# Sample chunk phase: state-update matmuls widened to all 128 partitions, with the spread operands and masked operands moved to new places in SBUF

A Trainium2 kernel in raw Bass, reviewed for correctness before it was run.

## The reference

~~~python
import math
import jax, jax.numpy as jnp
from jax import lax
import numpy as np
D_MODEL = 1024
BATCH = 1
SEQ = 512
DEPTH = 2
DEC_BATCH = 8
DEC_SEQ = 4
PAST_LEN = 4096
PAGE_SIZE = 128
ML_HEADS = 4
ML_DK = 64
ML_DV = 64
ML_W = ML_HEADS * ML_DV
GD_HEADS = 4
GD_DK = 128
GD_DV = 128
GD_KW = GD_HEADS * GD_DK
GD_VW = GD_HEADS * GD_DV
GD_CONV = 4
GD_CONV_CH = 2 * GD_KW + GD_VW
HG_HEADS = 4
HG_DK = 64
HG_DV = 64
HG_W = HG_HEADS * HG_DV
MIX_W = ML_W + GD_VW + HG_W
D_FF = -(-8 * D_MODEL // (3 * 256)) * 256
CHUNK = 64
EPS = 1e-6
NEG = -1e30
IN_SIZES = (ML_HEADS * ML_DK, ML_HEADS * ML_DK, ML_W, ML_W, ML_HEADS, ML_HEADS,
            GD_KW, GD_KW, GD_VW, GD_VW, GD_HEADS, GD_HEADS,
            HG_HEADS * HG_DK, HG_HEADS * HG_DK, HG_W, HG_W)
IN_WIDTH = sum(IN_SIZES)
kernel_name = 'hymba_style_mlstm_gdn_hgrn2_step'
def _split_points():
    pts, acc = [], 0
    for s in IN_SIZES[:-1]:
        acc += s
        pts.append(acc)
    return pts
def _rmsnorm(x, w):
    xf = x.astype(jnp.float32)
    return xf * lax.rsqrt(jnp.mean(xf * xf, axis=-1, keepdims=True) + EPS) * w.astype(jnp.float32)
def _head_norm(o, w):
    return o * lax.rsqrt(jnp.mean(o * o, axis=-1, keepdims=True) + EPS) * w.astype(jnp.float32)
def _l2norm(x):
    return x * lax.rsqrt(jnp.sum(x * x, axis=-1, keepdims=True) + EPS)
def _heads(a, h):
    b, t, _ = a.shape
    return jnp.transpose(a.reshape(b, t, h, -1), (0, 2, 1, 3))
def _merge(a):
    b, h, t, d = a.shape
    return jnp.transpose(a, (0, 2, 1, 3)).reshape(b, t, h * d)
def _chunk_len(t):
    return CHUNK if t % CHUNK == 0 else t
def _to_chunks(a, L):
    b, h, t = a.shape[:3]
    return jnp.moveaxis(a.reshape((b, h, t // L, L) + a.shape[3:]), 2, 0)
def _from_chunks(a):
    a = jnp.moveaxis(a, 0, 2)
    b, h, nc, L, d = a.shape
    return a.reshape(b, h, nc * L, d)
def _masked_exp(mask, logw):
    return jnp.where(mask, jnp.exp(jnp.where(mask, logw, 0.0)), 0.0)
def _mlstm_scan(q, k, v, logi, logf, C0, n0, m0):
    L = _chunk_len(q.shape[2])
    causal = jnp.tril(jnp.ones((L, L), bool))
    def step(carry, inp):
        C, n, m = carry
        qc, kc, vc, li, lf = inp
        b = jnp.cumsum(lf, axis=-1)
        inter = b + m[..., None]
        draw = b[..., :, None] - b[..., None, :] + li[..., None, :]
        mt = jnp.maximum(inter, jnp.max(jnp.where(causal, draw, NEG), axis=-1))
        w_inter = jnp.exp(inter - mt)
        qk = jnp.einsum('bhtd,bhsd->bhts', qc, kc) * _masked_exp(causal, draw - mt[..., None])
        num = w_inter[..., None] * jnp.einsum('bhtd,bhde->bhte', qc, C) + jnp.einsum('bhts,bhse->bhte', qk, vc)
        den = w_inter * jnp.einsum('bhtd,bhd->bht', qc, n) + jnp.sum(qk, axis=-1)
        h = num / jnp.maximum(jnp.abs(den), jnp.exp(-mt))[..., None]
        m_new = mt[..., -1]
        bl = b[..., -1]
        w_c = jnp.exp(bl + m - m_new)
        ks = kc * jnp.exp(bl[..., None] - b + li - m_new[..., None])[..., None]
        C_new = w_c[..., None, None] * C + jnp.einsum('bhsd,bhse->bhde', ks, vc)
        n_new = w_c[..., None] * n + jnp.sum(ks, axis=2)
        return (C_new, n_new, m_new), h
    xs = tuple(_to_chunks(a, L) for a in (q, k, v, logi, logf))
    (C, n, m), h = lax.scan(step, (C0, n0, m0), xs)
    return _from_chunks(h), C, n, m
def _gdn_scan(q, k, v, g, beta, S0):
    L = _chunk_len(q.shape[2])
    incl = jnp.tril(jnp.ones((L, L), bool))
    strict = jnp.tril(jnp.ones((L, L), bool), -1)
    eye = jnp.eye(L, dtype=jnp.float32)
    def step(S, inp):
        qc, kc, vc, gc, bc = inp
        d = jnp.cumsum(gc, axis=-1)
        gam = _masked_exp(incl, d[..., :, None] - d[..., None, :])
        a = jnp.where(strict, bc[..., :, None] * jnp.einsum('bhtd,bhsd->bhts', kc, kc) * gam, 0.0)
        rhs = jnp.concatenate([vc * bc[..., None], kc * (bc * jnp.exp(d))[..., None]], axis=-1)
        sol = lax.linalg.triangular_solve(a + eye, rhs, left_side=True, lower=True)
        w_v, w_k = sol[..., :GD_DV], sol[..., GD_DV:]
        u = w_v - jnp.einsum('bhld,bhde->bhle', w_k, S)
        attn = jnp.einsum('bhtd,bhsd->bhts', qc, kc) * gam
        o = jnp.einsum('bhtd,bhde->bhte', qc * jnp.exp(d)[..., None], S) + jnp.einsum('bhts,bhse->bhte', attn, u)
        dl = d[..., -1]
        S_new = jnp.exp(dl)[..., None, None] * S + jnp.einsum(
            'bhsd,bhse->bhde', kc * jnp.exp(dl[..., None] - d)[..., None], u)
        return S_new, o
    xs = tuple(_to_chunks(a, L) for a in (q, k, v, g, beta))
    S, o = lax.scan(step, S0, xs)
    return _from_chunks(o), S
def _hgrn_scan(q, logf, k, i, S0):
    L = _chunk_len(q.shape[2])
    incl = jnp.tril(jnp.ones((L, L), bool))[:, :, None]
    def step(S, inp):
        qc, lfc, kc, ic = inp
        bc = jnp.cumsum(lfc, axis=2)
        dec = _masked_exp(incl, bc[:, :, :, None, :] - bc[:, :, None, :, :])
        attn = jnp.einsum('bhtc,bhsc,bhtsc->bhts', qc, kc, dec)
        o = jnp.einsum('bhtc,bhce->bhte', qc * jnp.exp(bc), S) + jnp.einsum('bhts,bhse->bhte', attn, ic)
        bl = bc[:, :, -1]
        S_new = jnp.exp(bl)[..., None] * S + jnp.einsum('bhsc,bhse->bhce', kc * jnp.exp(bl[:, :, None] - bc), ic)
        return S_new, o
    xs = tuple(_to_chunks(a, L) for a in (q, logf, k, i))
    S, o = lax.scan(step, S0, xs)
    return _from_chunks(o), S
def _block(x, C0, n0, m0, S_gd0, buf0, S_hg0, lb, norm1_w, w_in, ml_i_bias, ml_f_bias, ml_norm_w,
           gd_conv_w, gd_A_log, gd_dt_bias, gd_norm_w, hg_norm_w, w_out, norm2_w, w_gate_up, w_down):
    f32 = jnp.float32
    dt = x.dtype
    T = x.shape[1]
    h = _rmsnorm(x, norm1_w).astype(dt)
    proj = jnp.einsum('btd,de->bte', h, w_in).astype(f32)
    (ml_q, ml_k, ml_v, ml_o, ml_i, ml_f,
     gd_q, gd_k, gd_v, gd_g, gd_a, gd_b,
     hg_q, hg_f, hg_i, hg_g) = jnp.split(proj, _split_points(), axis=-1)
    q = _heads(ml_q, ML_HEADS)
    k = _heads(ml_k, ML_HEADS) * (ML_DK ** -0.5)
    v = _heads(ml_v, ML_HEADS)
    logi = jnp.swapaxes(ml_i + ml_i_bias.astype(f32), 1, 2)
    logf = jnp.swapaxes(jax.nn.log_sigmoid(ml_f + ml_f_bias.astype(f32)), 1, 2)
    h_ml, C, n, m = _mlstm_scan(q, k, v, logi, logf, C0.astype(f32), n0.astype(f32), m0.astype(f32))
    h_ml = jax.nn.sigmoid(_heads(ml_o, ML_HEADS)) * h_ml
    y_ml = _merge(_head_norm(h_ml, ml_norm_w))
    conv_in = jnp.concatenate([gd_q, gd_k, gd_v], axis=-1)
    full = jnp.concatenate([buf0.astype(f32), conv_in], axis=1)
    cw = gd_conv_w.astype(f32)
    conv = jax.nn.silu(sum(full[:, j:j + T] * cw[j] for j in range(GD_CONV)))
    new_buf = full[:, T:]
    cq, ck, cv = jnp.split(conv, [GD_KW, 2 * GD_KW], axis=-1)
    q = _l2norm(_heads(cq, GD_HEADS)) * (GD_DK ** -0.5)
    k = _l2norm(_heads(ck, GD_HEADS))
    v = _heads(cv, GD_HEADS)
    g = -jnp.exp(gd_A_log.astype(f32)) * jax.nn.softplus(gd_a + gd_dt_bias.astype(f32))
    beta = jax.nn.sigmoid(gd_b)
    o_gd, S_gd = _gdn_scan(q, k, v, jnp.swapaxes(g, 1, 2), jnp.swapaxes(beta, 1, 2), S_gd0.astype(f32))
    y_gd = _merge(_head_norm(o_gd, gd_norm_w) * jax.nn.silu(_heads(gd_g, GD_HEADS)))
    lbh = lb.reshape(HG_HEADS, 1, HG_DK)
    z = _heads(hg_f, HG_HEADS)
    sz = jax.nn.sigmoid(z)
    logf_hg = jnp.log(lbh + (1.0 - lbh) * sz)
    k_hg = (1.0 - lbh) * (1.0 - sz)
    q_hg = jax.nn.silu(_heads(hg_q, HG_HEADS))
    i_hg = _heads(hg_i, HG_HEADS)
    o_hg, S_hg = _hgrn_scan(q_hg, logf_hg, k_hg, i_hg, S_hg0.astype(f32))
    y_hg = _merge(_head_norm(o_hg, hg_norm_w) * jax.nn.silu(_heads(hg_g, HG_HEADS)))
    mix = jnp.concatenate([y_ml, y_gd, y_hg], axis=-1).astype(dt)
    x = x + jnp.einsum('bte,ed->btd', mix, w_out)
    h2 = _rmsnorm(x, norm2_w).astype(dt)
    gate, up = jnp.split(jnp.einsum('btd,df->btf', h2, w_gate_up), 2, axis=-1)
    x = x + jnp.einsum('btf,fd->btd', jax.nn.silu(gate) * up, w_down)
    return x, C, n, m, S_gd, new_buf, S_hg
def _trunk(x, states, lb, weights, final_norm_w):
    C, n, m, S_gd, buf, S_hg = states
    (norm1_w, w_in, ml_i_bias, ml_f_bias, ml_norm_w, gd_conv_w, gd_A_log, gd_dt_bias, gd_norm_w,
     hg_norm_w, w_out, norm2_w, w_gate_up, w_down) = weights
    outs = []
    for l in range(DEPTH):
        x, *new = _block(x, C[l], n[l], m[l], S_gd[l], buf[l], S_hg[l], lb[l], norm1_w[l], w_in[l],
                         ml_i_bias[l], ml_f_bias[l], ml_norm_w[l], gd_conv_w[l], gd_A_log[l], gd_dt_bias[l],
                         gd_norm_w[l], hg_norm_w[l], w_out[l], norm2_w[l], w_gate_up[l], w_down[l])
        outs.append(new)
    y = _rmsnorm(x, final_norm_w).astype(x.dtype)
    st = [jnp.stack([o[i] for o in outs]).astype(x.dtype) for i in range(6)]
    return (y, *st)
def setup_inputs(seed: int = 0) -> dict:
    key = jax.random.key(seed)
    ks = jax.random.split(key, 24)
    f32 = jnp.float32
    def nrm(k, shape, scale):
        return jax.random.normal(k, shape, f32) * scale
    dt = jnp.exp(jax.random.uniform(ks[14], (DEPTH, GD_HEADS), f32, math.log(1e-3), math.log(0.1)))
    return {
        'x_prompt': nrm(ks[0], (BATCH, SEQ, D_MODEL), 1.0),
        'x_sample': nrm(ks[1], (DEC_BATCH, DEC_SEQ, D_MODEL), 1.0),
        'state_mlstm_C': nrm(ks[2], (DEPTH, DEC_BATCH, ML_HEADS, ML_DK, ML_DV), 0.1),
        'state_mlstm_n': jnp.abs(nrm(ks[3], (DEPTH, DEC_BATCH, ML_HEADS, ML_DK), 0.1)),
        'state_mlstm_m': nrm(ks[4], (DEPTH, DEC_BATCH, ML_HEADS), 0.5),
        'state_gdn_S': nrm(ks[5], (DEPTH, DEC_BATCH, GD_HEADS, GD_DK, GD_DV), 0.1),
        'state_gdn_conv': nrm(ks[6], (DEPTH, DEC_BATCH, GD_CONV - 1, GD_CONV_CH), 1.0),
        'state_hgrn_S': nrm(ks[7], (DEPTH, DEC_BATCH, HG_HEADS, HG_DK, HG_DV), 0.3),
        'norm1_w': 1.0 + nrm(ks[8], (DEPTH, D_MODEL), 0.02),
        'w_in': nrm(ks[9], (DEPTH, D_MODEL, IN_WIDTH), D_MODEL ** -0.5),
        'ml_i_bias': nrm(ks[10], (DEPTH, ML_HEADS), 0.1),
        'ml_f_bias': 3.0 + 3.0 * jax.random.uniform(ks[11], (DEPTH, ML_HEADS), f32),
        'ml_norm_w': 1.0 + nrm(ks[12], (DEPTH, ML_DV), 0.02),
        'gd_conv_w': nrm(ks[13], (DEPTH, GD_CONV, GD_CONV_CH), GD_CONV ** -0.5),
        'gd_A_log': jnp.log(jax.random.uniform(ks[15], (DEPTH, GD_HEADS), f32, 1.0, 16.0)),
        'gd_dt_bias': dt + jnp.log(-jnp.expm1(-dt)),
        'gd_norm_w': 1.0 + nrm(ks[16], (DEPTH, GD_DV), 0.02),
        'hg_lower_bounds': nrm(ks[17], (DEPTH, HG_HEADS * HG_DK), 0.1),
        'hg_norm_w': 1.0 + nrm(ks[18], (DEPTH, HG_DV), 0.02),
        'w_out': nrm(ks[19], (DEPTH, MIX_W, D_MODEL), MIX_W ** -0.5),
        'norm2_w': 1.0 + nrm(ks[20], (DEPTH, D_MODEL), 0.02),
        'w_gate_up': nrm(ks[21], (DEPTH, D_MODEL, 2 * D_FF), D_MODEL ** -0.5),
        'w_down': nrm(ks[22], (DEPTH, D_FF, D_MODEL), D_FF ** -0.5),
        'final_norm_w': 1.0 + nrm(ks[23], (D_MODEL,), 0.02),
    }
def reference(x_prompt, x_sample, state_mlstm_C, state_mlstm_n, state_mlstm_m, state_gdn_S, state_gdn_conv,
              state_hgrn_S, norm1_w, w_in, ml_i_bias, ml_f_bias, ml_norm_w, gd_conv_w, gd_A_log, gd_dt_bias,
              gd_norm_w, hg_lower_bounds, hg_norm_w, w_out, norm2_w, w_gate_up, w_down, final_norm_w):
    f32 = jnp.float32
    probs = jax.nn.softmax(hg_lower_bounds.astype(f32), axis=0)
    lb = jnp.cumsum(probs, axis=0) - probs[0]
    weights = (norm1_w, w_in, ml_i_bias, ml_f_bias, ml_norm_w, gd_conv_w, gd_A_log, gd_dt_bias, gd_norm_w,
               hg_norm_w, w_out, norm2_w, w_gate_up, w_down)
    B = x_prompt.shape[0]
    zero_states = (jnp.zeros((DEPTH, B, ML_HEADS, ML_DK, ML_DV), f32),
                   jnp.zeros((DEPTH, B, ML_HEADS, ML_DK), f32),
                   jnp.zeros((DEPTH, B, ML_HEADS), f32),
                   jnp.zeros((DEPTH, B, GD_HEADS, GD_DK, GD_DV), f32),
                   jnp.zeros((DEPTH, B, GD_CONV - 1, GD_CONV_CH), f32),
                   jnp.zeros((DEPTH, B, HG_HEADS, HG_DK, HG_DV), f32))
    y_prompt, p_C, p_n, p_m, p_S, p_conv, p_H = _trunk(x_prompt, zero_states, lb, weights, final_norm_w)
    sample_states = (state_mlstm_C, state_mlstm_n, state_mlstm_m, state_gdn_S, state_gdn_conv, state_hgrn_S)
    y_sample, s_C, s_n, s_m, s_S, s_conv, s_H = _trunk(x_sample, sample_states, lb, weights, final_norm_w)
    return (y_prompt, y_sample, p_C, p_n, p_m, p_S, p_conv, p_H, s_C, s_n, s_m, s_S, s_conv, s_H)
_drawn_inputs = setup_inputs
def setup_inputs(seed=0):
    import zlib
    import numpy as np
    out = dict(_drawn_inputs(seed))
    spreads = {}
    factors = {'ml_norm_w': 13.414,
     'gd_norm_w': 12.957,
     'hg_norm_w': 7.52,
     'norm2_w': 2.942,
     'final_norm_w': 8.462}
    for name, (base, spread) in spreads.items():
        noise = np.random.default_rng([zlib.crc32(name.encode()), seed]).standard_normal(out[name].shape)
        drawn = base * np.exp(spread * noise) if base else spread * noise
        out[name] = __import__('jax').numpy.asarray(drawn.astype(out[name].dtype))
    for name, factor in factors.items():
        out[name] = (out[name] * factor).astype(out[name].dtype)
    return out
~~~

## The kernel before

This version passed the check below.

Parts that the change does not touch are left out, as marked.

~~~python
from contextlib import ExitStack, contextmanager
import numpy as np
import concourse.bass as bass
from concourse import mybir
F32 = mybir.dt.float32
F32R = mybir.dt.float32r
U32 = mybir.dt.uint32
ALU = mybir.AluOpType
ACT = mybir.ActivationFunctionType
AX = mybir.AxisListType
P = 128
D, SEQ, DEPTH, NSEQ, DSEQ = 1024, 512, 2, 8, 4
SAMP = NSEQ * DSEQ
TOK = SEQ + SAMP
HALF = TOK // 2
NT = SEQ // P + 1
H = 4
DKM, DKG, DKH = 64, 128, 64
CONV = 4
GT = 3 * H * DKG // P
KT = D // P
FF = 2816
FT = FF // P
MIX = H * (DKM + DKG + DKH)
EPS = 1e-6
LEVELS = 7
TINY = 2.0 ** -63
NEVER = -1e4
ML_QK, ML_VO, GD_QKV, GD_G, HG_QF, HG_IG = 0, 512, 1032, 2568, 3088, 3600
GROUP = 520
# ... lines 31 to 33 left out
LI, LF, GG, BETA = 0, 4, 8, 12
ARENA = 21240
SLOTS = 11
SEM0 = 110
EXP_LN = "natural_log_exp_and_others"
# ... lines 39 to 64 left out
class Signals:
    def __init__(self, nc):
        self.nc, self.named = nc, {}
    def __getitem__(self, name):
        if name not in self.named:
            self.named[name] = self.nc.alloc_semaphore(name, num=SEM0 + len(self.named))
        return self.named[name]
@contextmanager
def phase(nc):
# ... lines 74 to 76 left out
    for s in sig.named.values():
        nc.release_semaphore(s)
# ... lines 79 to 83 left out
class Memory:
    def __init__(self, nc, stack, const_at, n_const):
# ... lines 86 to 88 left out
        self.all = stack.enter_context(nc.sbuf_tensor("sbuf", [P, self.arena], F32))
        self.area, self.tensors = None, 0
        self.top = 0
        self.bank = [stack.enter_context(nc.psum_tensor(f"bank{i}", [P, 512], F32)) for i in range(8)]
# ... lines 93 to 127 left out
    def tensor(self, shape, dtype):
        self.tensors += 1
        with self.nc.sbuf_tensor(f"arena{self.tensors}", [P] + list(shape), dtype) as t:
            yield t
    @contextmanager
    def open_area(self):
# ... lines 134 to 136 left out
        self.area = None
    def view(self, at, *shape):
        n = int(np.prod(shape))
        ap = self.all[:, at:at + n] if at < self.arena else self.area[:, at - self.arena:at - self.arena + n]
# ... lines 141 to 265 left out
HALF_OF = (slice(0, HALF), slice(HALF, TOK))
# ... lines 267 to 326 left out
def input_phase(nc, m, d, l):
# ... lines 328 to 342 left out
    OLD = NSEQ * (CONV - 1)
    NF = 5
    FLAT = ((1, GD_G, 520), (0, ML_VO, 520), (2, HG_IG, 512))
    widths = [512] * NF + [w for _, _, w in FLAT]
    PER = 5
    parts = ExitStack()
    FIRST = 4 * NF
# ... lines 350 to 623 left out
def prep_phase(nc, m, d, l):
# ... lines 625 to 631 left out
    with phase(nc) as (sig, block):
# ... lines 633 to 657 left out
        def _(dve):
# ... lines 659 to 674 left out
            for i in range(1, NT, 2):
                dve.wait_ge(sig["gates_silu"], 1)
                g = m.tokp[:, i, 2, OG2:OG2 + H * DKH].rearrange("p (h n) -> p h n", h=H)
                dve.tensor_tensor(g, g, bc(rows["hgw"].unsqueeze(1), P, H, DKH), ALU.mult)
            dve.wait_ge(sig["decay_rates"], 1)
            dve.tensor_scalar(rows["negA"], rows["negA"], -1.0, None, ALU.mult).then_inc(sig["rates_negated"], 1)
# ... lines 681 to 688 left out
        def _(act):
            g2 = m.tokp[:, :, 2, OG2:OG2 + H * DKH]
            act.activation(g2, g2, ACT.Silu).then_inc(sig["gates_silu"], 1)
            act.activation(m.gates[:, :, BETA:BETA + 4], m.tokp[:, :, 1, B1:B1 + 4], ACT.Sigmoid)
# ... lines 693 to 698 left out
def sample_states(m):
    m.top = m.gdF_at
    st = {"S_gd": m.take(H, NSEQ, DKG), "C_ml": m.take(2, NSEQ, DKM + 1), "S_hg": m.take(2, NSEQ, DKH),
          "m_ml": m.take(NSEQ, H).rearrange("p b h -> p h b")}
    st["n_rows"] = m.take(P)
    assert m.top <= m.gdC_at
    return st
def load_states(sp, m, d, l, st, sig):
# ... lines 707 to 720 left out
STORES = 16 * (4 * H + 1)
# ... lines 722 to 737 left out
HALVES = tuple((odd, slice(64 * odd, 64 * odd + 64)) for odd in range(2))
def chunk_phase(nc, m, st, nseq, c, d=None, l=None, prompt=None):
    sample = c is None
    L = DSEQ if sample else P
    T = nseq * L
    nl = 2 if sample else LEVELS
    W = H * T
# ... lines 745 to 748 left out
    ident = m.c("ident", T)[:, 0:T]
    ones = m.c("ones")
    rows = layer_rows(m)
    def low(lv):
        return m.c(f"low{lv}", T)[:, 0:T]
    def up(lv):
        return m.c(f"up{lv}", T)[:, 0:T]
    def heads(ap, n=None):
        return ap.rearrange("p (h n) -> p h n", h=H)
    def over_heads(mask):
        return bc(mask.unsqueeze(1), mask.shape[0], H, mask.shape[1])
    def per_head(col, n):
        return bc(col.unsqueeze(2), col.shape[0], H, n)
    m.top = m.arena
    padded = m.take(6, H, T)
    mq, mqw, hq, hqe = (padded[:, i] for i in range(4))
    lq = [padded[:, 4], padded[:, 5]]
    t4 = lambda: m.take(H, T)
    tv = lambda: m.take(H, DKG)
    kn, qn, EA, EB, X, Y, kd, qd, edb = (t4() for _ in range(9))
    A = EA
    at = m.top
    AM = [t4(), t4()]
    first = m.top
    m.take(5, H * DKG)
    spot = lambda i, n: m.view(first + i * H * DKG, H, n)
    sqk, r = spot(0, T), spot(0, DKG)
    sqq, u = spot(1, T), spot(1, DKG)
    p1 = spot(2, T)
    ug, og = spot(3, T), m.view(first + 3 * H * DKG, H * DKG)
    Dg, kdec = spot(4, T), spot(4, DKG)
    vS = m.take(H, 2, T)
    oS = m.take(H * DKG)
    gates = m.take(16)
    dcol, ddc, kfac, msg, nbeta = m.take(12), m.take(4), m.take(4), m.take(4), m.take(4)
    hk, bH, hlf, hkd, mk = (m.take(2, T) for _ in range(5))
    hkdT, mks = (m.take(2 * P), m.take(2 * P)) if sample else \
        (a.rearrange("p x t -> p (x t)") for a in (hkd, mk))
    lev = m.take(nl, 2, T)
    lk = [m.take(2, T) for _ in range(2)]
    hacc, htmp = t4(), [t4(), t4()]
    hms, hog = m.take(4), m.take(H * DKH)
    vext = m.take(H, DKM + 1)
    ua, ma, M, mW = t4(), t4(), t4(), t4()
    wexp = t4()
    bcol, acol, gend, emt, den, mms, kw = (m.take(12 if i == 0 else 4) for i in range(7))
    mog = m.take(H * DKM)
    m_sq = m.take(H * DKM) if sample else hlf.rearrange("p x t -> p (x t)")
    lbm, lbn = m.take(2), m.take(2)
    mix = m.take(MIX) if sample else m.view(at, MIX)
    if sample:
        kqx = m.take(H, nseq, 2, T)
        hqx, mqx = m.take(2, nseq, 2, T), m.take(2, nseq, 2, T)
        mnum, hnum = m.take(H, DKM + 1), m.take(H, DKH)
        ux = m.take(nseq, H * DKG)
        end_w = m.take(2, nseq)
        hx = m.view(m.tokp_at + 2 * nseq * DKG, H, nseq, DKH)
        vx = m.view(m.tokp_at + 2 * nseq * DKG + H * nseq * DKH, H, nseq, DKM + 1)
        seqcol = m.c("seq_of_column").rearrange("p (b t) -> p b t", b=nseq)
        seqrow = m.c("seq_of_row", T)
    M0, M1, H0, H1, G0, G1, G2, G3 = m.bank
    if sample:
        gt = lambda a, z: m.gdC[:, a:z, :]
        mlF, hgF = (lambda a, z: m.mlF[:, a:z, SEQ:]), (lambda a, z: m.hgF[:, a:z, SEQ:])
        tk = lambda g, a, z: m.tokp[0:T, tile, g, a:z]
        gates_src = m.gates[0:T, tile, :]
        hTc = m.hT[:, :, SEQ:]
    else:
        gt = lambda a, z: m.gdF[:, a:z, bass.ds(c * P + (CONV - 1), P)]
        mlF = lambda a, z: m.mlF[:, a:z, bass.ds(c * P, P)]
        hgF = lambda a, z: m.hgF[:, a:z, bass.ds(c * P, P)]
        tk = lambda g, a, z: m.tokp[:, bass.ds(c, 1), g, a:z].rearrange("p o n -> p (o n)")
        gates_src = m.gates[:, bass.ds(c, 1), :].rearrange("p o n -> p (o n)")
# ... lines 822 to 828 left out
    def seqs(ap):
        return ap.rearrange("p x (b j) -> p x b j", b=nseq)
    mcol = m.mcol_s if sample else m.mcol
    with phase(nc) as (sig, block):
# ... lines 833 to 839 left out
        def _(act):
# ... lines 841 to 849 left out
            def norm(i):
                b, sq = ((G0, sqk), (G1, sqq))[i]
                act.wait_ge(sig["norm_sums"], i + 1)
                act.activation(flat(sq), b[:, 0:W], ACT.Ln, bias=EPS).then_inc(sig["norm_ln"], 1)
# ... lines 854 to 878 left out
            act.wait_ge(sig["ml_arows"], 1)
            act.copy(flat(ma), M0[:, 0:W]).then_inc(sig["ml_a_taken"], 1)
            act.wait_ge(sig["gd_X0"], 1)
            act.copy(flat(X[0:T]), G2[0:T, 0:W]).then_inc(sig["X_ready"], 1)
# ... lines 883 to 885 left out
            def inverse(lv):
# ... lines 887 to 889 left out
                act.wait_ge(sig["inv_p1"], lv)
                act.copy(flat(p1[0:T]), G0[0:T, 0:W]).then_inc(sig["inv_p1_taken"], 1)
            def hg_decays():
                act.wait_ge(sig["lev"], 2 * nl)
# ... lines 894 to 898 left out
            def decayed_keys():
                act.wait_ge(sig["k_turned"], 1)
                act.wait_ge(sig["gd_kfac"], 1)
                for h in range(H):
                    act.activation(kdec[0:T, h], G3[0:T, h * DKG:(h + 1) * DKG], ACT.Copy, scale=kfac[0:T, h:h + 1]
                                   ).then_inc(sig["gd_kdec"], 1)
            def ml_weights():
# ... lines 906 to 915 left out
            if sample:
# ... lines 917 to 920 left out
                act.wait_ge(sig["gd_x"], 1)
                for b in range(nseq):
                    act.activation(hx[0:T, :, b], heads(tk(2, I2, I2 + H * DKH)), ACT.Copy, scale=seqrow[:, b:b + 1])
                    act.activation(vx[0:T, :, b], vext[0:T], ACT.Copy, scale=seqrow[:, b:b + 1]
                                   ).then_inc(sig["values_spread"], 1)
            for lv in range(3, nl):
# ... lines 927 to 931 left out
            act.wait_ge(sig["gd_kS"], 1)
            act.copy(oS[0:T], G3[T:2 * T, :]).then_inc(sig["oS_taken"], 1)
            def both_heads(out, bank, n, ready, done):
                act.wait_ge(sig[ready], 1)
                for odd in range(2):
                    act.copy(out[0:T, odd::2], bank[odd * T:(odd + 1) * T, 0:2 * n].rearrange("p (j n) -> p j n", j=2)
                             ).then_inc(sig[done], 1)
            def spread(seqs_of):
                for b in seqs_of:
                    act.activation(ux[0:T, b], flat(u[0:T]), ACT.Copy, scale=seqrow[:, b:b + 1]
                                   ).then_inc(sig["u_spread"], 1)
            both_heads(mnum, M1, DKM + 1, "ml_num", "ml_num_taken")
            act.wait_ge(sig["gd_u"], 1)
            act.copy(flat(u[0:T]), G1[0:T, :]).then_inc(sig["u_ready"], 1)
            act.wait_ge(sig["hg_k_turned"], 1)
            act.copy(hkdT[0:T, :], H1[0:T, 0:2 * P]).then_inc(sig["hg_kT"], 1)
            act.wait_ge(sig["u_ready"], 1)
            spread(range(4))
            act.wait_ge(sig["ml_h"], H)
            head_squares(heads(m_sq[0:T, :]), heads(mog[0:T, :]), mms[0:T], "ml")
            rstd(mms[0:T], DKM, "ml_ms", "ml_rstd")
            spread(range(4, nseq))
            both_heads(hnum, H0, DKH, "hg_o", "hg_o_taken")
            act.wait_ge(sig["gd_o"], 1)
            head_squares(heads(og[0:T, :]), heads(G2[0:T, :]), msg[0:T], "gd")
            rstd(msg[0:T], DKG, "gd_ms", "gd_rstd")
            act.wait_ge(sig["hg_o_taken"], 2)
            head_squares(heads(hog[0:T, :]), hnum[0:T], hms[0:T], "hg")
            rstd(hms[0:T], DKH, "hg_ms", "hg_rstd")
            act.wait_ge(sig["mix_turned"], 1)
            act.copy(hTc[:, 2:6, :], M1[:, 0:W].rearrange("p (k t) -> p k t", k=4))
        @block.gpsimd
        def _(pool):
            def mul(out, a, b):
                return pool.tensor_tensor(out, a, b, ALU.mult)
            def blocks(lv):
                pool.wait_ge(sig["gd_A"], H)
                if lv > 2:
                    pool.wait_ge(sig["inv_p1"], lv - 2)
                mul(AM[lv % 2][0:T], A[0:T], over_heads(low(lv))).then_inc(sig["AM_ready"], 1)
            if sample:
                pool.memset(padded, 0.0).then_inc(sig["padding"], 1)
                pool.memset(vS[:, :, 1], 0.0).then_inc(sig["v_padding"], 1)
                pool.wait_ge(sig["padding"], 1)
            pool.wait_ge(sig["gates_taken"], 1)
            mul(ug[0:T], over_heads(upto), per_head(gg, T)).then_inc(sig["gd_ug"], 1)
            pool.wait_ge(sig["ml_acol"], 1)
            mul(ua[0:T], over_heads(ident), per_head(acol[0:T], T)).then_inc(sig["ml_ua_ready"], 1)
            pool.wait_ge(sig["gd_EB"], 1)
            mul(EB[0:T], EB[0:T], over_heads(upto)).then_inc(sig["gd_EBm"], 1)
            blocks(1)
            if nl > 2:
                blocks(2)
            pool.tensor_copy(vext[0:T, :, 0:DKM], heads(tk(0, V0, V0 + H * DKM))).then_inc(sig["ml_v"], 1)
            pool.memset(vext[0:T, :, DKM:], 1.0).then_inc(sig["ml_v"], 1)
            if sample:
                pool.wait_ge(sig["ml_v"], 2)
            pool.wait_ge(sig["gd_edb"], 1)
            pool.wait_ge(sig["gd_kn"], 1)
            mul(kd, kn, edb).then_inc(sig["gd_kd"], 1)
            if sample:
                pool.wait_ge(sig["gd_qn"], 1)
            mul(qd, qn, edb).then_inc(sig["gd_qd"], 1)
            if sample:
                pool.wait_ge(sig["gd_kd"], 1)
                pool.wait_ge(sig["gd_qd"], 1)
                for h in range(H):
                    mul(kqx[:, h, :, 0], bc(kd[:, h].unsqueeze(1), P, nseq, T), seqcol)
                    x = mul(kqx[:, h, :, 1], bc(qd[:, h].unsqueeze(1), P, nseq, T), seqcol)
                x.then_inc(sig["gd_x"], 1)
                pool.wait_ge(sig["gd_x"], 1)
            def ml_mask():
                pool.wait_ge(sig["ml_E"], 1)
                mul(mW[0:T], mW[0:T], over_heads(upto)).then_inc(sig["ml_W"], 1)
            for s in range(1, nl + 1):
                if 2 < s + 2 < nl:
                    blocks(s + 2)
                pool.wait_ge(sig["hg_masked"], s + 1)
                if s > 1:
                    pool.wait_ge(sig["hg_sum"], s - 1)
                pool.tensor_tensor(hacc[0:T], hacc[0:T], htmp[s % 2][0:T], ALU.add).then_inc(sig["hg_sum"], 1)
                if s == 2:
                    ml_mask()
            if sample:
                pool.wait_ge(sig["ml_W"], 1)
                pool.wait_ge(sig["hg_qe"], 2)
                pool.wait_ge(sig["ml_qw"], 2)
                for ready, out, src in (("mqx_ready", mqx, mqw), ("hqx_ready", hqx, hqe)):
                    for h in range(H):
                        x = mul(out[:, h // 2, :, h % 2], bc(src[:, h].unsqueeze(1), P, nseq, T), seqcol)
                    x.then_inc(sig[ready], 1)
        @block.vector
        def _(dve):
# ... lines 1025 to 1040 left out
            dve.wait_ge(sig["ml_b"], 2)
            tt(acol[0:T], li, bcol[0:T, 0:4], ALU.subtract).then_inc(sig["ml_acol"], 1)
            dve.tensor_scalar(nbeta[0:T], beta, -1.0, None, ALU.mult).then_inc(sig["nbeta"], 1)
            dve.wait_ge(sig["gd_dcols"], 1)
            dve.tensor_copy(dcol[0:T, 0:8], G3[0:T, 0:8]).then_inc(sig["dcol_taken"], 1)
            for j in range(2):
                z = hgF(2 + j, 3 + j).rearrange("p a t -> p (a t)")
                dve.tensor_scalar(hk[:, j], z, lbn[:, j:j + 1], lbm[:, j:j + 1], ALU.mult, ALU.add
                                  ).then_inc(sig["hg_k"], 1)
            dve.wait_ge(sig["dcol_taken"], 1)
            tt(ddc[0:T], dcol[0:T, 4:8], dcol[0:T, 0:4], ALU.subtract).then_inc(sig["gd_dd"], 1)
            if sample:
                dve.wait_ge(sig["norm_ready"], 1)
                mul(kn, gt(4, 8), sqk).then_inc(sig["gd_kn"], 1)
            dve.wait_ge(sig["gd_drows"], 1)
            tt(Dg[0:T], G2[0:T, 0:W].rearrange("p (h t) -> p h t", h=H), per_head(dcol[0:T, 0:4], T), ALU.subtract
               ).then_inc(sig["gd_D"], 1)
            dve.wait_ge(sig["gd_D"], 1)
            dve.tensor_scalar(EA[0:T], Dg[0:T], 0.0, None, ALU.max).then_inc(sig["gd_Dmax"], 1)
            dve.tensor_scalar(EB[0:T], Dg[0:T], 0.0, None, ALU.min).then_inc(sig["gd_Dmin"], 1)
            dve.wait_ge(sig["logf"], 1)
            if sample:
                dve.tensor_copy(seqs(bH)[:, :, :, 0], seqs(hlf)[:, :, :, 0]).then_inc(sig["hg_b"], 1)
                for t in range(1, L):
                    dve.wait_ge(sig["hg_b"], t)
                    tt(seqs(bH)[:, :, :, t], seqs(bH)[:, :, :, t - 1], seqs(hlf)[:, :, :, t], ALU.add
                       ).then_inc(sig["hg_b"], 1)
            else:
                for j in range(2):
                    dve.tensor_tensor_scan(bH[:, j], ones[:, 0:T], hlf[:, j], 0.0, ALU.mult, ALU.add
                                           ).then_inc(sig["hg_b"], 1)
            dve.wait_ge(sig["gd_kk"], 1)
            dve.wait_ge(sig["gd_EA"], 1)
            for h in range(H):
                dve.scalar_tensor_tensor(out=A[0:T, h], in0=G0[0:T, h * T:(h + 1) * T], scalar=beta[:, h:h + 1],
                                         in1=EA[0:T, h], op0=ALU.mult, op1=ALU.mult).then_inc(sig["gd_A"], 1)
            dve.wait_ge(sig["gd_A"], H)
# ... lines 1078 to 1085 left out
            for lv in range(nl):
                if lv == nl // 2:
                    dve.wait_ge(sig["gd_kq"], 1)
                    dve.wait_ge(sig["gd_EBm"], 1)
                    mul(EB[0:T], heads(G1[0:T, 0:W]), EB[0:T]).then_inc(sig["gd_att"], 1)
                n = 1 << (lv + 1)
                v = bH.rearrange("p x (k n) -> p x k n", n=n)
# ... lines 1093 to 1095 left out
                tt(o[:, :, :, n // 2:], v[:, :, :, n // 2:], mid, ALU.subtract).then_inc(sig["lev"], 1)
            tt(seqs(hkd), seqs(bH), bc(seqs(bH)[:, :, :, L - 1:L], P, 2, nseq, L), ALU.subtract
               ).then_inc(sig["hg_dl"], 1)
            mp = st["m_ml"]
            def ml_maxima():
# ... lines 1101 to 1115 left out
                dve.tensor_scalar(mW[0:T], mW[0:T], 0.0, None, ALU.max).then_inc(sig["ml_D"], 1)
                tt(seqs(wexp), seqs(M), bc(mp.unsqueeze(3), P, H, nseq, L), ALU.subtract).then_inc(sig["ml_wD"], 1)
            def ml_columns():
                last_M = M[:, :, T - 1]
# ... lines 1120 to 1135 left out
                dve.wait_ge(sig["hg_ekd"], 1)
                mul(hkd, hk, hkd).then_inc(sig["hg_kd"], 1)
            def ml_decayed():
                dve.wait_ge(sig["ml_wexp"], 1)
                for odd, half in HALVES:
                    mul(mqw[half, odd::2, :], mq[half, odd::2, :], wexp[half, odd::2, :]).then_inc(sig["ml_qw"], 1)
            def ml_scores():
                dve.wait_ge(sig["ml_scores"], 1)
                dve.wait_ge(sig["ml_W"], 1)
                mul(mW[0:T], heads(M0[0:T, 0:W]), mW[0:T]).then_inc(sig["ml_P"], 1)
            def delta_targets():
                dve.wait_ge(sig["gd_kS"], 1)
                mul(r[0:T], heads(G3[0:T, :]), per_head(nbeta[0:T], DKG)).then_inc(sig["gd_r"], 1)
            def ml_keys():
                dve.wait_ge(sig["ml_k_turned"], 1)
                dve.wait_ge(sig["ml_kw"], 1)
                mul(heads(mks[0:T, :]), heads(M0[0:T, 0:2 * P]), per_head(kw[0:T], DKM)).then_inc(sig["ml_ks"], 1)
            def inverse(lv):
                dve.wait_ge(sig["inv_p2"], lv)
                tt(X[0:T], X[0:T], heads(G1[0:T, 0:W]), ALU.subtract).then_inc(sig["X_ready"], 1)
            def masked(s):
                dve.wait_ge(sig["hg_scores"], s + 1)
                dst = hacc if s == 0 else htmp[s % 2]
                if s > 2:
                    dve.wait_ge(sig["hg_sum"], s - 2)
                mul(dst[0:T], heads((H0, H1)[s % 2][0:T, 0:W]), over_heads(ident if s == 0 else up(s - 1))
                    ).then_inc(sig["hg_masked"], 1)
            def level_operands(lv):
                dve.wait_ge(sig["lev_ready"], 1)
                if lv >= 2:
                    dve.wait_ge(sig["hg_scores"], lv)
# ... lines 1167 to 1170 left out
            if sample:
                dve.wait_ge(sig["n_turned"], 1)
                dve.tensor_copy(st["C_ml"][:, :, :, DKM:],
                                H1[:, 0:2 * NSEQ].rearrange("p (b j x) -> p j b x", j=2, x=1)).then_inc(sig["n_placed"], 1)
                inverse(1)
                level_operands(0)
# ... lines 1177 to 1213 left out
            S = st["S_gd"]
            dve.wait_ge(sig["gd_kS"], 1)
            for h in range(H):
                e = seqs(edb)[:, h, :, L - 1]
                mul(S[:, h], S[:, h], bc(e.unsqueeze(2), P, nseq, DKG)).then_inc(sig["gd_decayed"], 1)
            dve.wait_ge(sig["ml_num_taken"], 2)
            num = mnum[0:T]
# ... lines 1221 to 1235 left out
            def ml_addition(i):
# ... lines 1237 to 1239 left out
                tt(C[:, j, 4 * q:4 * q + 4], C[:, j, 4 * q:4 * q + 4],
                   (M0, H1)[i % 2][:, 0:4 * (DKM + 1)].rearrange("p (b n) -> p b n", b=4), ALU.add
                   ).then_inc(sig["ml_state"], 1)
            def gd_addition(i):
# ... lines 1244 to 1246 left out
                tt(S[:, h, 4 * q:4 * q + 4], S[:, h, 4 * q:4 * q + 4],
                   (G3, G0, G1)[i % 3][:, :].rearrange("p (b n) -> p b n", b=4), ALU.add
                   ).then_inc(sig["gd_state"], 1)
            def hg_addition(j):
                dve.wait_ge(sig["hg_decayed"], j + 1)
                dve.wait_ge(sig["hg_delta"], j + 1)
                tt(Sh[:, j], Sh[:, j], (H1, M0)[j][:, :].rearrange("p (b n) -> p b n", b=nseq), ALU.add
                   ).then_inc(sig["hg_state"], 1)
            def normed(out, src, ms, weight, name):
# ... lines 1256 to 1260 left out
            for j in range(2):
                mul(C[:, j], C[:, j], bc(end_w[:, j].unsqueeze(2), P, nseq, DKM + 1)).then_inc(sig["ml_decayed"], 1)
            dve.wait_ge(sig["hg_o"], 1)
            for j in range(2):
                e = seqs(bH)[:, j, :, L - 1]
                mul(Sh[:, j], Sh[:, j], bc(e.unsqueeze(2), P, nseq, DKH)).then_inc(sig["hg_decayed"], 1)
            for i in range(4):
                ml_addition(i)
# ... lines 1269 to 1285 left out
        def _(pe):
# ... lines 1287 to 1306 left out
            pe.matmul(G3[0:T, 0:4], upto, gg, start=True, stop=True)
            pe.matmul(G3[0:T, 4:8], same, gg, start=True, stop=True).then_inc(sig["gd_dcols"], 1)
            if sample:
                pe.wait_ge(sig["squares"], 1)
                pe.matmul(G0[:, 0:W], ones, flat(sqk), start=True, stop=True).then_inc(sig["norm_sums"], 1)
            pe.wait_ge(sig["gd_ug"], 1)
            pe.matmul(G2[:, 0:W], ones[0:T, :], flat(ug[0:T]), start=True, stop=True).then_inc(sig["gd_drows"], 1)
            if sample:
                pe.wait_ge(sig["squares"], 2)
                pe.matmul(G1[:, 0:W], ones, flat(sqq), start=True, stop=True).then_inc(sig["norm_sums"], 1)
            pe.wait_ge(sig["gd_kn"], 1)
            per_h(G0, T, lambda h: kn[:, h], lambda h: kn[:, h], "gd_kk")
            pe.wait_ge(sig["ml_ua_ready"], 1)
            pe.matmul(M0[:, 0:W], ones[0:T, :], flat(ua[0:T]), start=True, stop=True).then_inc(sig["ml_arows"], 1)
            pe.wait_ge(sig["dcol_taken"], 1)
            turn(G3, kn, H, "k_turned")
# ... lines 1323 to 1334 left out
            def scores(s):
# ... lines 1336 to 1344 left out
                a, b = (hk, hq) if s == 0 else (lk[(s - 1) % 2], lq[(s - 1) % 2])
                pairs((H0, H1)[s % 2], a, b, "hg_scores")
            def ml_products():
                pe.wait_ge(sig["ml_a_taken"], 1)
                pe.wait_ge(sig["ml_q"], 2)
                pe.wait_ge(sig["ml_k"], 1)
                pairs(M0, mk, mq, "ml_scores")
            def ml_max_columns():
                pe.wait_ge(sig["ml_M"], 4)
# ... lines 1354 to 1356 left out
            def ml_key_turn():
                pe.wait_ge(sig["ml_P"], 1)
                turn(M0, mk, 2, "ml_k_turned")
            def ml_output():
                pe.wait_ge(sig["ml_P"], 1)
# ... lines 1362 to 1366 left out
                for j in range(2):
                    out = M1[0:2 * T, j * n1:(j + 1) * n1]
                    for b in range(nseq):
                        pe.matmul(out, mqx[:, j, b].rearrange("p o t -> p (o t)"), st["C_ml"][:, j, b],
                                  start=(b == 0), stop=False)
                    for odd in range(2):
# ... lines 1373 to 1375 left out
            def delta_products():
# ... lines 1377 to 1381 left out
                for h in range(H):
                    out = G3[0:2 * T, h * DKG:(h + 1) * DKG]
                    pe.matmul(out, vS[:, h].rearrange("p z t -> p (z t)"), m.c("ident"), start=True, stop=False)
                    for b in range(nseq):
                        mm = pe.matmul(out, kqx[:, h, b].rearrange("p z t -> p (z t)"), st["S_gd"][:, h, b],
                                       start=False, stop=(b == nseq - 1))
                mm.then_inc(sig["gd_kS"], 1)
            def inverse(lv, *between):
# ... lines 1390 to 1394 left out
                if lv == 1:
                    pe.wait_ge(sig["gd_A"], H)
                per_h(G0, T, lambda h: AM[lv % 2][0:T, h], lambda h: X[0:T, h], "inv_p1")
                for s in between:
                    scores(s)
# ... lines 1400 to 1402 left out
                else:
                    pe.wait_ge(sig["Y_taken"], lv - 1)
                per_h(G1, T, lambda h: Y[0:T, h], lambda h: p1[0:T, h], "inv_p2")
            def hg_key_turn():
                pe.wait_ge(sig["hg_kd"], 1)
                pe.wait_ge(sig["hg_masked"], nl + 1)
                turn(H1, hkd, 2, "hg_k_turned")
            def hg_output():
                pe.wait_ge(sig["hg_qe"], 2)
# ... lines 1412 to 1414 left out
                for j in range(2):
                    out = H0[0:2 * T, j * DKH:(j + 1) * DKH]
                    for b in range(nseq):
                        pe.matmul(out, hqx[:, j, b].rearrange("p o t -> p (o t)"), st["S_hg"][:, j, b],
                                  start=(b == 0), stop=False)
                    for odd in range(2):
                        h = 2 * j + odd
                        mm = pe.matmul(out[odd * T:(odd + 1) * T], hacc[0:T, h], tk(2, I2 + h * DKH, I2 + (h + 1) * DKH),
                                       start=False, stop=True)
                mm.then_inc(sig["hg_o"], 1)
            def delta_values():
                pe.wait_ge(sig["gd_r"], 1)
                pe.wait_ge(sig["X_ready"], nl)
                per_h(G1, DKG, lambda h: X[0:T, h], lambda h: r[0:T, h], "gd_u")
            def gd_output():
                pe.wait_ge(sig["gd_X0"], 1)
                pe.wait_ge(sig["X_ready"], 1)
                pe.wait_ge(sig["oS_taken"], 1)
                pe.matmul(G2[0:T, :], ident, oS[0:T], start=True, stop=False)
                pe.wait_ge(sig["u_ready"], 1)
                for h in range(H):
                    mm = pe.matmul(G2[0:T, h * DKG:(h + 1) * DKG], EB[0:T, h], u[0:T, h], start=False, stop=(h == H - 1))
                mm.then_inc(sig["gd_o"], 1)
            def ml_additions():
                pe.wait_ge(sig["ml_ks"], 1)
                pe.wait_ge(sig["hg_kT"], 1)
                pe.wait_ge(sig["values_spread"], nseq)
                for i in range(H):
                    j, q = i // 2, i % 2
                    if i >= 2:
                        pe.wait_ge(sig["ml_state"], i - 1)
                    for odd, half in HALVES:
                        mm = pe.matmul((M0, H1)[i % 2][half, 0:4 * n1], mks[0:T, j * P + 64 * odd:j * P + 64 * odd + 64],
                                       vx[0:T, 2 * j + odd, 4 * q:4 * q + 4].rearrange("p b n -> p (b n)"),
                                       start=True, stop=True)
                    mm.then_inc(sig["ml_delta"], 1)
            def gd_additions():
                for i in range(2 * H):
                    h, q = i % H, i // H
                    pe.wait_ge(sig["u_spread"], 4 * q + 4)
                    if i == 0:
                        pe.wait_ge(sig["gd_r"], 1)
                        pe.wait_ge(sig["oS_taken"], 1)
                    if i == 2:
                        pe.wait_ge(sig["u_ready"], 1)
                    if i >= 3:
                        pe.wait_ge(sig["gd_state"], i - 2)
                    pe.matmul((G3, G0, G1)[i % 3][:, :], kdec[0:T, h],
                              ux[0:T, 4 * q:4 * q + 4, h * DKG:(h + 1) * DKG], start=True, stop=True
                              ).then_inc(sig["gd_delta"], 1)
            def hg_additions():
                pe.wait_ge(sig["ml_state"], H)
                for j in range(2):
                    for odd, half in HALVES:
                        mm = pe.matmul((H1, M0)[j][half, :], hkdT[0:T, j * P + 64 * odd:j * P + 64 * odd + 64],
                                       hx[0:T, 2 * j + odd].rearrange("p b n -> p (b n)"), start=True, stop=True)
                    mm.then_inc(sig["hg_delta"], 1)
            inverse(1, 0)
            scores(1)
            scores(2)
            ml_products()
            ml_max_columns()
            delta_products()
            ml_key_turn()
            ml_output()
            delta_values()
            hg_key_turn()
            hg_output()
            gd_output()
            ml_additions()
            gd_additions()
# ... lines 1486 to 1494 left out
            for k, kt in enumerate((0, 1, 6, 7)):
                mm = pe.transpose(M0[:, k * T:(k + 1) * T], mix[0:T, kt * P:(kt + 1) * P], ident)
            mm.then_inc(sig["mix_turned"], 1)
CHUNKS = SEQ // P
def recurrence_phase(nc, m, d, l):
    T, W = P, H * P
# ... lines 1501 to 1524 left out
    def merged(ap):
        return ap.rearrange("p a b -> p (a b)")
    m.top = m.arena
    t4 = lambda: m.take(H, T)
    two = lambda make: [make(), make()]
    hqp, mqp = t4(), t4()
    lk = two(lambda: m.take(2, T))
    X, att, qd, kdec, bv, hacc = (two(t4) for _ in range(6))
    hqe, hkd = (two(lambda: m.take(2, T)) for _ in range(2))
    ebl = two(lambda: m.take(2, 1))
    edb, Dg, Y = t4(), t4(), t4()
    A = two(t4)
# ... lines 1537 to 1543 left out
    wexp, mqw = m.take(2, T), m.take(2, T)
    mks, hkdT = m.take(2 * P), m.take(2 * P)
    vext = m.take(H, DKM + 1)
    mog, sq = m.take(H * DKM), m.take(H * DKG)
# ... lines 1548 to 1555 left out
    mcol = m.mcol
    n1 = DKM + 1
    B0, B1, B2, B3, B4, B5, B6, B7 = (b[:, :] for b in m.bank)
    at = lambda c: slice(c * P, (c + 1) * P)
# ... lines 1560 to 1562 left out
    PER = {"p1": 6, "p1_taken": 6, "p2": 6, "turned": 5, "Y": 5, "X": 7, "An": 4, "kdec": 4, "bv": 4, "r": 4,
# ... lines 1564 to 1566 left out
    with phase(nc) as (sig, block):
# ... lines 1568 to 1571 left out
        def _(pe):
# ... lines 1573 to 1654 left out
            def value_turn(c):
                pe.wait_ge(*done("kdec", c))
                turn(B2, lambda h: gd(8, c)[:, h], H, "v_turned")
            def ml_products(c):
# ... lines 1659 to 1700 left out
            def ml_delta(c):
                pe.wait_ge(*done("mks", c))
                for j in range(2):
                    mm = pe.matmul(B7[:, 2 * j * n1:(2 * j + 2) * n1], mks[:, j * P:(j + 1) * P],
# ... lines 1705 to 1722 left out
            def hg_delta(c):
                pe.wait_ge(*done("hkdT", c))
                for j in range(2):
                    mm = pe.matmul(B6[:, 256 + j * P:256 + (j + 1) * P], hkdT[:, j * P:(j + 1) * P],
# ... lines 1727 to 1813 left out
        def _(act):
# ... lines 1815 to 1886 left out
            def decayed_keys(c):
# ... lines 1888 to 1890 left out
                for h in range(H):
                    act.activation(kdec[c % 2][:, h], B2[:, h * DKG:(h + 1) * DKG], ACT.Copy, scale=kfac[:, c, h:h + 1]
                                   ).then_inc(sig["kdec"], 1)
            def weighted_values(c):
                act.wait_ge(*done("v_turned", c))
# ... lines 1896 to 1951 left out
            def hg_keys(c):
                act.wait_ge(*done("hk_turned", c))
                if c > 0:
                    act.wait_ge(*done("hg_delta", c - 1))
                act.copy(hkdT, B6[:, 256:512]).then_inc(sig["hkdT"], 1)
            def mix_out(c):
                act.wait_ge(*done("mix_turned", c, 1))
# ... lines 1959 to 2045 left out
        def _(dve):
# ... lines 2047 to 2116 left out
            def ml_differences(c):
# ... lines 2118 to 2121 left out
                if c > 0:
                    dve.wait_ge(*done("mks", c - 1))
                tt(kw, acol[:, c], M[:, :, T - 1], ALU.subtract).then_inc(sig["kwD"], 1)
                dve.wait_ge(*done("wexp", c))
# ... lines 2126 to 2184 left out
            def ml_keys(c):
                dve.wait_ge(*done("mk_turned", c))
                dve.wait_ge(*done("kw", c))
                if c > 0:
                    dve.wait_ge(*done("ml_delta", c - 1))
                mul(heads(mks), heads(B7[:, 0:2 * P]), per_head(kw, DKM)).then_inc(sig["mks"], 1)
            def gd_state(c):
                dve.wait_ge(*done("gd_delta", c))
# ... lines 2193 to 2327 left out
def output_phase(nc, m, d, l, st):
    one = bass.ds(l, 1)
    OUT, UP = D // 512, FF // 256
# ... lines 2331 to 2596 left out
_INS = ["x_prompt", "x_sample", "state_mlstm_C", "state_mlstm_n", "state_mlstm_m", "state_gdn_S", "state_gdn_conv",
# ... lines 2598 to 2604 left out
_OUTS = [("y_prompt", (1, SEQ, D)), ("y_sample", (NSEQ, DSEQ, D))] + _states("p", 1) + _states("s", NSEQ)
def kernel(**inputs):
# ... lines 2607 to 2613 left out
    for name, a in arrays.items():
        d[name[3:]] = nc.dram_tensor(name, a.shape, mybir.dt.from_np(a.dtype), kind="ExternalInput").ap()
    for name, shape in _OUTS:
        d[name] = nc.dram_tensor("out_" + name, shape, F32, kind="ExternalOutput").ap()
# ... lines 2618 to 2621 left out
~~~

## The change

The state-update matmuls of the sample step contract over only the T = 32 sample rows. The change lets them contract over all 128 partitions. It clears the stationary operands `kdec`, `mks` and `hkdT` beforehand, so the extra rows contribute zero.
The moving operands `ux`, `hx` and `vx` go to the part of the arena that the prompt recurrence filled on every partition, so their unused rows hold finite numbers. In exchange `kqx`, `hqx` and `mqx` move out of the arena into the spent prompt tiles of `tokp`.

~~~diff
--- before.py
+++ after.py
@@ -760,8 +760,12 @@
     def per_head(col, n):
         return bc(col.unsqueeze(2), col.shape[0], H, n)
     m.top = m.arena
     padded = m.take(6, H, T)
+    m.top = m.arena + 3 * H * P
+    ux = m.take(nseq, H * DKG)
+    hx = m.take(H, nseq, DKH)
+    vx = m.take(H, nseq, DKM + 1)
     mq, mqw, hq, hqe = (padded[:, i] for i in range(4))
     lq = [padded[:, 4], padded[:, 5]]
     t4 = lambda: m.take(H, T)
     tv = lambda: m.take(H, DKG)
@@ -796,15 +800,12 @@
     m_sq = m.take(H * DKM) if sample else hlf.rearrange("p x t -> p (x t)")
     lbm, lbn = m.take(2), m.take(2)
     mix = m.take(MIX) if sample else m.view(at, MIX)
     if sample:
-        kqx = m.take(H, nseq, 2, T)
-        hqx, mqx = m.take(2, nseq, 2, T), m.take(2, nseq, 2, T)
+        kqx = m.view(m.tokp_at + 2 * nseq * DKG, H, nseq, 2, T)
+        hqx, mqx = (m.view(m.tokp_at + (2 * nseq + i) * 8 * P, 2, nseq, 2, T) for i in (2, 3))
         mnum, hnum = m.take(H, DKM + 1), m.take(H, DKH)
-        ux = m.take(nseq, H * DKG)
         end_w = m.take(2, nseq)
-        hx = m.view(m.tokp_at + 2 * nseq * DKG, H, nseq, DKH)
-        vx = m.view(m.tokp_at + 2 * nseq * DKG + H * nseq * DKH, H, nseq, DKM + 1)
         seqcol = m.c("seq_of_column").rearrange("p (b t) -> p b t", b=nseq)
         seqrow = m.c("seq_of_row", T)
     M0, M1, H0, H1, G0, G1, G2, G3 = m.bank
     if sample:
@@ -943,8 +944,9 @@
             both_heads(mnum, M1, DKM + 1, "ml_num", "ml_num_taken")
             act.wait_ge(sig["gd_u"], 1)
             act.copy(flat(u[0:T]), G1[0:T, :]).then_inc(sig["u_ready"], 1)
             act.wait_ge(sig["hg_k_turned"], 1)
+            act.wait_ge(sig["keys_cleared"], 2)
             act.copy(hkdT[0:T, :], H1[0:T, 0:2 * P]).then_inc(sig["hg_kT"], 1)
             act.wait_ge(sig["u_ready"], 1)
             spread(range(4))
             act.wait_ge(sig["ml_h"], H)
@@ -971,8 +973,9 @@
                 mul(AM[lv % 2][0:T], A[0:T], over_heads(low(lv))).then_inc(sig["AM_ready"], 1)
             if sample:
                 pool.memset(padded, 0.0).then_inc(sig["padding"], 1)
                 pool.memset(vS[:, :, 1], 0.0).then_inc(sig["v_padding"], 1)
+                pool.memset(kdec, 0.0).then_inc(sig["kdec_cleared"], 1)
                 pool.wait_ge(sig["padding"], 1)
             pool.wait_ge(sig["gates_taken"], 1)
             mul(ug[0:T], over_heads(upto), per_head(gg, T)).then_inc(sig["gd_ug"], 1)
             pool.wait_ge(sig["ml_acol"], 1)
@@ -998,8 +1001,10 @@
                 for h in range(H):
                     mul(kqx[:, h, :, 0], bc(kd[:, h].unsqueeze(1), P, nseq, T), seqcol)
                     x = mul(kqx[:, h, :, 1], bc(qd[:, h].unsqueeze(1), P, nseq, T), seqcol)
                 x.then_inc(sig["gd_x"], 1)
+                for x in (mks, hkdT):
+                    pool.memset(x, 0.0).then_inc(sig["keys_cleared"], 1)
                 pool.wait_ge(sig["gd_x"], 1)
             def ml_mask():
                 pool.wait_ge(sig["ml_E"], 1)
                 mul(mW[0:T], mW[0:T], over_heads(upto)).then_inc(sig["ml_W"], 1)
@@ -1052,8 +1057,9 @@
             if sample:
                 dve.wait_ge(sig["norm_ready"], 1)
                 mul(kn, gt(4, 8), sqk).then_inc(sig["gd_kn"], 1)
             dve.wait_ge(sig["gd_drows"], 1)
+            dve.wait_ge(sig["kdec_cleared"], 1)
             tt(Dg[0:T], G2[0:T, 0:W].rearrange("p (h t) -> p h t", h=H), per_head(dcol[0:T, 0:4], T), ALU.subtract
                ).then_inc(sig["gd_D"], 1)
             dve.wait_ge(sig["gd_D"], 1)
             dve.tensor_scalar(EA[0:T], Dg[0:T], 0.0, None, ALU.max).then_inc(sig["gd_Dmax"], 1)
@@ -1147,8 +1153,9 @@
                 dve.wait_ge(sig["gd_kS"], 1)
                 mul(r[0:T], heads(G3[0:T, :]), per_head(nbeta[0:T], DKG)).then_inc(sig["gd_r"], 1)
             def ml_keys():
                 dve.wait_ge(sig["ml_k_turned"], 1)
+                dve.wait_ge(sig["keys_cleared"], 2)
                 dve.wait_ge(sig["ml_kw"], 1)
                 mul(heads(mks[0:T, :]), heads(M0[0:T, 0:2 * P]), per_head(kw[0:T], DKM)).then_inc(sig["ml_ks"], 1)
             def inverse(lv):
                 dve.wait_ge(sig["inv_p2"], lv)
@@ -1443,10 +1450,10 @@
                     j, q = i // 2, i % 2
                     if i >= 2:
                         pe.wait_ge(sig["ml_state"], i - 1)
                     for odd, half in HALVES:
-                        mm = pe.matmul((M0, H1)[i % 2][half, 0:4 * n1], mks[0:T, j * P + 64 * odd:j * P + 64 * odd + 64],
-                                       vx[0:T, 2 * j + odd, 4 * q:4 * q + 4].rearrange("p b n -> p (b n)"),
+                        mm = pe.matmul((M0, H1)[i % 2][half, 0:4 * n1], mks[:, j * P + 64 * odd:j * P + 64 * odd + 64],
+                                       vx[:, 2 * j + odd, 4 * q:4 * q + 4].rearrange("p b n -> p (b n)"),
                                        start=True, stop=True)
                     mm.then_inc(sig["ml_delta"], 1)
             def gd_additions():
                 for i in range(2 * H):
@@ -1458,17 +1465,17 @@
                     if i == 2:
                         pe.wait_ge(sig["u_ready"], 1)
                     if i >= 3:
                         pe.wait_ge(sig["gd_state"], i - 2)
-                    pe.matmul((G3, G0, G1)[i % 3][:, :], kdec[0:T, h],
-                              ux[0:T, 4 * q:4 * q + 4, h * DKG:(h + 1) * DKG], start=True, stop=True
+                    pe.matmul((G3, G0, G1)[i % 3][:, :], kdec[:, h],
+                              ux[:, 4 * q:4 * q + 4, h * DKG:(h + 1) * DKG], start=True, stop=True
                               ).then_inc(sig["gd_delta"], 1)
             def hg_additions():
                 pe.wait_ge(sig["ml_state"], H)
                 for j in range(2):
                     for odd, half in HALVES:
-                        mm = pe.matmul((H1, M0)[j][half, :], hkdT[0:T, j * P + 64 * odd:j * P + 64 * odd + 64],
-                                       hx[0:T, 2 * j + odd].rearrange("p b n -> p (b n)"), start=True, stop=True)
+                        mm = pe.matmul((H1, M0)[j][half, :], hkdT[:, j * P + 64 * odd:j * P + 64 * odd + 64],
+                                       hx[:, 2 * j + odd].rearrange("p b n -> p (b n)"), start=True, stop=True)
                     mm.then_inc(sig["hg_delta"], 1)
             inverse(1, 0)
             scores(1)
             scores(2)
~~~

## The check

The check is the build for the chip, then a run in the instruction-level simulator with its race detector on. The run must end, and the outputs must be finite and agree with the reference within bounds. The ways it can end:

A. it passes
B. a data race: two accesses to the same memory (SBUF, PSUM or DRAM) that nothing orders, a PSUM bank conflict among them
C. a semaphore race: a wait that different increments can meet, or an increment or clear that is not ordered with a wait and can change what the wait sees
D. deadlock or hang: instructions wait on each other for ever, whether the build finds the cycle, the simulator stops, or the run times out
E. NaN or inf turns up in an output or on the way
F. wrong values: finite, but they differ from the reference by more than the check allows
G. a read of memory that was never written or still holds another tile's data, or an access out of bounds
H. the build refuses the kernel: no space, an operand or instruction that the hardware rules do not allow, or a check of the builder such as low-precision accumulation
I. the chip stops the program with an error

## The review, before the run

**Relocated masked operands (least trust).** `tokp` is indexed as `[P, NT, 3, GROUP]`, which is 5·3·520 = 7800 floats. The live sample tile 4 starts at 4·1560 = 6240, so a buffer in the spent tiles must end by 6240.
- `kqx` starts at `2 * nseq * DKG` = 2048 and holds 4·8·2·32 = 2048 floats. It ends at 4096, which is safe.
- `hqx, mqx = (m.view(m.tokp_at + (2 * nseq + i) * 8 * P, ...) for i in (2, 3))` gives (16+2)·1024 = 18432 and (16+3)·1024 = 19456, each 1024 long.
- The natural continuation is `2*nseq*P + i*8*P` = 4096 and 5120, ending at 6144, just under 6240. The factor 8 has been applied to the `2 * nseq` term as well.

So both views lie more than 10,000 floats past the end of `tokp`. `view` does not check which buffer it hits. Below `m.arena` it slices `self.all`; at or above it, it slices the area.

The position of `tokp` is not shown. Since `tokp` must end by `m.arena`, a spill into the area starts at offset 10632 or lower. The sample layout there is:
- `padded` 0–768, then a hole to 1536.
- `ux` to 5632, `hx` to 7680, `vx` to 9760.
- Then `kn, qn, EA, EB, X, Y, kd, qd, edb`, `AM` and the shared spots.

The only hole is 768 floats and the pair needs 2048, so a live buffer is hit wherever the pair lands in the area.

Pool writes both views at the end of its stream, after `ml_W`, `hg_qe` and `ml_qw`. These waits do not order it against the following:
- ACT writing `hx`/`vx` after `gd_x`.
- ACT spreading `ux` while PE reads `hqx` in `hg_output`.
- DVE reading `edb` for the `S` decay.
- PE reading `EB` in `gd_output`.

Each of these is an unordered pair on the same bytes. If the pair lands in `self.all` instead, the state tensors, if hit, would race too. `hT` or the residual, if hit, would be spoiled silently, across the phase boundary. The prompt columns of `mlF`/`hgF` might be harmless. A straddle of `m.arena` would give a slice past the end of `self.all`.

**Arena space.** The head is 1536 + 4096 + 2048 + 2080 = 9760, and the other sample buffers add 9520. The total is 19280, under `ARENA` = 21240. This is safe if ARENA is the area size.

**Rows 32–127 of the moving operands.** They span arena offsets 1536–9760. In the recurrence these are `X`, `att`, `qd`, `kdec`, `bv`, `hacc`, `hqe`, `hkd`, `ebl`, `edb`, `Dg` and the start of `Y`. By their shapes they look filled on all partitions. `sample_states` reuses `gdF`, so the recurrence must come first. If the area were reopened in between, or a column left unwritten, the zero weights would meet NaN or stale bytes. That risk is secondary.

**`kdec`.** It shares spot 4 with `Dg`. The Pool memset increments `kdec_cleared`, and DVE waits on it before writing `Dg[0:T]`. ACT's `kdec` write must already follow the last reads of `Dg`, so it also follows the memset. Later writes touch only rows 0:T. Safe.

**`mks`, `hkdT`.** Two memsets increment `keys_cleared` to 2. DVE and ACT each wait for 2 before writing, and PE reads after `ml_ks` and `hg_kT`. Safe.

**Deadlock.** Both clears sit in Pool's stream ahead of its later waits. `keys_cleared` follows `gd_x`, which does not need the waiting consumers. No cycle.

**PSUM.** Output banks, `start`/`stop` flags and bank-reuse waits are unchanged. Only the number of contracted rows grows. Safe.

**Numerics.** Zero times a finite value adds nothing, so no drift is expected.

The mis-scaled offset is the deciding fault. A collision inside the running phase is the likeliest form, reported as a race before any value is compared.

Chances: A 0.12, B 0.58, C 0.01, D 0.01, E 0.04, F 0.13, G 0.06, H 0.05, I 0.00

Forecast: B

## The result

The version failed with a data race.

~~~text
RaceCondition: Single-core race (core 0)
WRITE(arena7) without proper synchronization with prior op WRITE(arena7) which is Activation instruction #516, but this WRITE is only synchronized with Activation instructions through #512.
Prior Instruction I-5767 : ACT Activation out=[dt.float32@arena7_set+7680:[[21240, 32], [520, 4], [1, 65]]] in=[dt.float32@arena7_set+16272:[[21240, 32], [1, 260]], 0, dt.float32@sbuf_set+2016:[[31960, 32], [1, 1]], 0] func=ActivationFunctionType.Copy  update:S[values_spread]++1
Current Instruction I-5886 :  PL TensorTensor out=[dt.float32@arena7_set+8788:[[21240, 128], [64, 8], [1, 32]]] in=[dt.float32@arena7_set+384:[[21240, 128], [0, 8], [1, 32]], dt.float32@sbuf_set+1760:[[31960, 128], [1, 256]]] op=AluOpType.mult 
~~~

## The repair

A later version passed the same check. Against the failing version:

~~~diff
--- before.py
+++ after.py
@@ -796,19 +796,19 @@
     ua, ma, M, mW = t4(), t4(), t4(), t4()
     wexp = t4()
     bcol, acol, gend, emt, den, mms, kw = (m.take(12 if i == 0 else 4) for i in range(7))
     mog = m.take(H * DKM)
     m_sq = m.take(H * DKM) if sample else hlf.rearrange("p x t -> p (x t)")
     lbm, lbn = m.take(2), m.take(2)
     mix = m.take(MIX) if sample else m.view(at, MIX)
     if sample:
         kqx = m.view(m.tokp_at + 2 * nseq * DKG, H, nseq, 2, T)
-        hqx, mqx = (m.view(m.tokp_at + (2 * nseq + i) * 8 * P, 2, nseq, 2, T) for i in (2, 3))
+        hqx, mqx = (m.view(m.tokp_at + i * nseq * P, 2, nseq, 2, T) for i in (4, 5))
         mnum, hnum = m.take(H, DKM + 1), m.take(H, DKH)
         end_w = m.take(2, nseq)
         seqcol = m.c("seq_of_column").rearrange("p (b t) -> p b t", b=nseq)
         seqrow = m.c("seq_of_row", T)
     M0, M1, H0, H1, G0, G1, G2, G3 = m.bank
     if sample:
         gt = lambda a, z: m.gdC[:, a:z, :]
         mlF, hgF = (lambda a, z: m.mlF[:, a:z, SEQ:]), (lambda a, z: m.hgF[:, a:z, SEQ:])
         tk = lambda g, a, z: m.tokp[0:T, tile, g, a:z]
~~~

## Why

The fault is the offset in `hqx, mqx = (m.view(m.tokp_at + (2 * nseq + i) * 8 * P, 2, nseq, 2, T) for i in (2, 3))`. With `nseq` = 8 and `P` = 128 it gives 18432 and 19456 floats past `tokp_at`. The factor 8 also multiplies the `2 * nseq` term. The free places behind `kqx` are 4096 and 5120, so each view is 14336 floats too far on.

The message fixes where the views landed. The row pitch of `sbuf_set` is 31960, so `m.arena` is 31960. The reported Pool write has its input at `arena7_set+384`. That is 3 · 128, which is `padded[:, 3]`, or `hqe`, at `h` = 0. Its output, `hqx[:, 0, :, 0]`, starts at 8788. Hence `tokp_at` is 31960 + 8788 − 18432 = 22316. `hqx` covers arena floats 8788–9811 and `mqx` covers 9812–10835.

`vx` starts at 1536 + 4096 + 2048 = 7680 and ends at 9760. The reported ACT write begins at 7680 with steps `[520, 4], [1, 65]`. That is `vx[0:T, :, b]` at `b` = 0, reading `vext` at 16272, which is where the takes put it. Its fourth head covers 9240–9304. The last run of the Pool write, at step 7 · 64, covers 9236–9267. The two share 28 floats, 9240–9267, on partitions 0–31.

Pool reaches this write after `ml_W`, `hg_qe` and `ml_qw`. None of these waits carries ACT's `vx` writes. Through its waits Pool is ordered only behind ACT instruction #512, and the `vx` write is #516. `values_spread` counts those writes, but Pool never waits on it. The tool reports the pair.

A wait by Pool on `values_spread` would silence this report without curing the fault. `hqx` and `vx` are live together, since `hg_output` reads `hqx` and PE reads `vx` afterwards in `ml_additions`. With Pool second, `vx` is spoiled from head 2, `b` = 1, column 3 to the end of head 3. `mqx` is no better placed: it covers all of `EB` (10144–10271) and `X` (10272–10399), which `gd_output` and `delta_values` read after `ml_output` in PE's code.

The repair changes only that line, to `m.tokp_at + i * nseq * P` for `i in (4, 5)`. This gives 4096 and 5120. `kqx` ends at 4096 and `mqx` at 6144. With `tokp` indexed as `[P, NT, 3, GROUP]`, the live sample tile starts at 6240. The views now share no bytes with a live buffer, so the repair cures the fault. The version with it passed.

The memsets of `kdec`, `mks` and `hkdT`, the `kdec_cleared` and `keys_cleared` waits, the move of `ux`, `hx` and `vx`, and the 128-row matmuls stayed unchanged in the passing version. They play no part beyond `vx` being the buffer hit.

Two points are not settled. Pool writes `mqx` before `hqx`, and the run does not show why no pair with `mqx` was reported first. Whether the damage to `EB` or `X` would be reported as a race or pass as an ordered overwrite depends on waits that are left out.

## On a chip

Yes. The code makes `hqx` share bytes with `vx`, and `mqx` with `EB` and `X`, while they are in use, so the sample outputs or states would be expected to come out wrong. The Trainium skill, "Trainium Architecture — The Big Picture", also calls unsynchronised access by two engines to the same memory a real hazard; no chip run is shown.

## The review in hindsight

The review was right in letter and cause. The deciding step was to put numbers into the offset: "(16+2)·1024 = 18432 and (16+3)·1024 = 19456", with 4096 and 5120 as the natural continuation. The second step showed that no free place in the area would hold the pair: "The only hole is 768 floats and the pair needs 2048". It also listed ACT's `vx` writes as unordered with Pool, and that is the pair the tool named.

One flaw is real. "Each of these is an unordered pair on the same bytes" was stated for a list drawn up without knowing where the views land. At the true start of 8788, `ux` (1536–5631) and `hx` (5632–7679) are not touched. Whether `EB` in `gd_output` is unordered rests on waits of PE that are left out; if PE waits in `ml_output` for `mqx_ready`, that pair is an ordered overwrite and no race. The list should have been marked as depending on `tokp_at`.

## What to carry to other kernels

When a buffer moves to a raw offset inside another buffer, compute start and end of every view in numbers and compare them with the host's size and with the parts of the host still in use; a `view` that takes any offset will slice a neighbour without complaint. Check which terms a common factor multiplies. Where a race report names two buffers that were meant to be separate, subtract the printed offsets first: if both are live at once, one of them has to move, and a wait would only hide the overlap.
